# A change to a kernel

A Trainium2 kernel in raw Bass. Each change is traced through the code before it is run; then its result is given, and at the end why.

## The inputs

From the reference program:

~~~python
D_MODEL = 1024
BATCH = 1
SEQ = 1024
DEPTH = 2
CHUNK = 64
N_MIXERS = 3
HEAD_DIM = 64
ROPE_THETA = 10000.0
NORM_EPS = 1e-6
SWA_HEADS = D_MODEL // HEAD_DIM
SWA_KV_HEADS = SWA_HEADS // 8
SWA_GROUP = SWA_HEADS // SWA_KV_HEADS
SWA_WINDOW = 128
SWA_WINDOW_CHUNKS = SWA_WINDOW // CHUNK
SWA_KEYS = SWA_WINDOW_CHUNKS * CHUNK
SWA_Q_WIDTH = SWA_HEADS * HEAD_DIM
SWA_KV_WIDTH = SWA_KV_HEADS * HEAD_DIM
GMLP_BLOCK = 128
GMLP_WIDTH = 2 * D_MODEL
GMLP_GROUPS = 8
GMLP_GROUP_WIDTH = GMLP_WIDTH // GMLP_GROUPS
SB_HEADS = D_MODEL // HEAD_DIM
SB_BLOCK = 128
MLP_HIDDEN = 4 * D_MODEL
N_SWA_LAYERS = (DEPTH + N_MIXERS - 1) // N_MIXERS
N_GMLP_LAYERS = (DEPTH + N_MIXERS - 2) // N_MIXERS
N_SB_LAYERS = (DEPTH + N_MIXERS - 3) // N_MIXERS
MAX_POS_OFFSET = 4096
kernel_name = 'hybrid_chunk_causal_swa_gmlp_stickbreaking_trunk'
~~~

The reference program's inputs, by name, type and shape:

~~~text
x: float32 [1, 1024, 1024]
c: float32 [1, 1024]
positions: int32 [1, 1024]
norm1_gain: float32 [2, 1024]
norm2_gain: float32 [2, 1024]
mod_w: float32 [2, 1024, 6144]
mod_b: float32 [2, 6144]
swa_w_qkv: float32 [1, 1024, 1280]
swa_q_gain: float32 [1, 64]
swa_k_gain: float32 [1, 64]
swa_sinks: float32 [1, 16]
swa_w_o: float32 [1, 1024, 1024]
gmlp_w_uv: float32 [1, 1024, 4096]
gmlp_v_gain: float32 [1, 2048]
gmlp_w_s: float32 [1, 8, 128, 128]
gmlp_s_bias: float32 [1, 8, 128]
gmlp_w_o: float32 [1, 2048, 1024]
sb_w_qkv: float32 [0, 1024, 3072]
sb_w_o: float32 [0, 1024, 1024]
mlp_w1: float32 [2, 1024, 4096]
mlp_w2: float32 [2, 4096, 1024]
~~~

## The kernel

This version passes the check below. Parts that the changes do not touch are left out, as marked.

~~~python
import concourse.bass as bass
from concourse import mybir
from contextlib import ExitStack
D = 1024
S = 1024
P = 128
KC = D // P
HALF = 512
HEADS, KV, HD = 16, 2, 64
GROUP = HEADS // KV
CHUNK = 64
NCH = S // CHUNK
PAD = CHUNK
# ... lines 14 to 22 left out
PI = 3.1415925
TWO_PI = 6.283185307179586
LAG = 3
# ... lines 26 to 31 stand in the diff
U_MLP = [U_WO + 2 * KC, 0]
U_GV = U_MLP[0] + MLP_UNITS + KC
U_GU = U_GV + VCH
# ... lines 35 to 48 left out
SECOND = [U_WO + KC, U_GV - KC, U_MLP[1] - KC]
# ... lines 50 to 55 left out
def build(nc, x_in, c_in, pos_in, weights, mod_w, cols, mats, ws_in, bias_in, q_dram, v_dram, out):
# ... lines 57 to 61 left out
    with ctx:
        def sb(name, shape, dt=f32, where=ctx):
            return where.enter_context(nc.sbuf_tensor(name, shape, dt))
        def sem(name):
            return ctx.enter_context(nc.semaphore(name))
# ... lines 67 to 78 left out
        root = sb("root", [P, 4 * KC])
# ... lines 80 to 84 left out
        h_hi = sb("h_hi", [P, KC, S], f32r)
        h_lo = sb("h_lo", [P, KC, S], f32r)
        with ExitStack() as attn:
            kf = sb("kf", [P, PAD + S], f32, attn)
            vt = sb("vt", [P, PAD + S], f32, attn)
# ... lines 90 to 101 stand in the diff
        with ExitStack() as late:
            mod_late = sb("mod_late", [P, 2 * KC, S], where=late)
        with ExitStack() as gv:
# ... lines 105 to 123 left out
        pp = [ctx.enter_context(nc.psum_tensor(f"pp{i}", [P, S], f32)) for i in range(4)]
# ... lines 125 to 138 left out
        evac = [sem("evac0"), sem("evac1")]
# ... lines 140 to 146 left out
        mt_used = sem("mt_used")
# ... lines 148 to 154 left out
        q_rc, q_rb, q_bc, q_cs = sem("q_rc"), sem("q_rb"), sem("q_bc"), sem("q_cs")
        k_swap, k_roped, kf_in = sem("k_swap"), sem("k_roped"), sem("kf_in")
        q_turned = sem("q_turned")
# ... lines 158 to 164 stand in the diff
        pv_mm, o_hi, o_lo = (sem(n) for n in ("pv_mm", "o_hi", "o_lo"))
        sinks_in = sem("sinks_in")
        relu, hd_hi, hid = sem("relu"), sem("hd_hi"), sem("hid")
# ... lines 168 to 191 left out
        def score_tile(t):
            return (pp[0], pp[3])[t % 2][:, :].rearrange("p (a c) -> p a c", a=2)[:, :, 0:2 * (P + 1)].rearrange(
                "p a (b k) -> p a b k", b=2)
        def copied_by_vector(t):
            return t % 4 == 0
        def out_tokens(tile, u):
            quarter, n = u // (NCH // 2), 2 * (u % (NCH // 2))
# ... lines 199 to 224 left out
        def _(sp):
            sp.dma_start(cond[:, 0, :], c_in).then_inc(c_ld, 16)
            sp.dma_start(colt[:, :], cols).then_inc(const_in, 16)
            sp.dma_start(ones[:, :], mats[:, 1, :]).then_inc(const_in, 16)
            sp.dma_start(ident[:, :], mats[:, 0, :]).then_inc(const_in, 16)
            sp.dma_start(qa[:, 0, :].bitcast(i32), pos_in).then_inc(pos_s, 16)
            for i in range(4):
                sp.dma_start(x[:, 2 * i:2 * i + 2, :], x_in[:, 2 * i:2 * i + 2, :]).then_inc(x_ld[i], 16)
            for q in range(2 * KC):
                if q == KC:
                    for s in range(2):
                        sp.dma_start(w_raw[:, s, :, :], weights[(KC, 0)[s]]).then_inc(raw_in[s], 16)
                sp.dma_start(mod_first[:, q, :], mod_w[q]).then_inc(mf_in[q], 16)
            def load_block(pair, s, skip=0):
                sp.wait_ge(lo_done, pair * 2 + (s - 1))
                sp.dma_start(w_raw[:, s, :, :], weights[pair * 2 + (s + skip)]).then_inc(raw_in[s], 16)
            def load_down(layer, g, h, q):
                s = 1 - q % 2
                if q < 2:
                    sp.wait_ge(lo_done, mlp_pair(layer, g, h) * 2 + (4 + q))
                else:
                    sp.wait_ge(d_lo, phase(layer, g, h, 4 * DOWN_PAIRS, 4 * (q - 1) + 1))
                sp.dma_start(w_raw[:, s, :, :].rearrange("p (m c) f -> p m c f", m=2),
                             weights[bass.ds(g * 16 + (W_MLP[layer] + KC + 2 * q), 2), :, 4 * h:4 * h + 4, :]
                             .rearrange("m p c f -> p m c f")).then_inc(d_in[s], 16)
            def load_up(layer, g, h, r):
# ... lines 251 to 253 left out
                if r == 2:
                    sp.wait_ge(d_lo, phase(layer, g, h, 4 * DOWN_PAIRS, 1))
                elif r == 5:
                    sp.wait_ge(d_lo, phase(layer, g, h, 4 * DOWN_PAIRS, 4 * 3 + 1))
                else:
                    sp.wait_ge(lo_done, pair * 2 + (s - 1))
                sp.dma_start(w_raw[:, s, :, :],
                             weights[g * 16 + (W_MLP[layer] + n + KC * (n // KC))]).then_inc(raw_in[s], 16)
            def load_mlp(layer):
                sp.wait_ge(lo_done, U_MLP[layer] + 1)
                with sp.Fori(0, FAST) as g:
# ... lines 265 to 270 left out
                sp.wait_ge(d_lo, phase(layer, FAST, 0, 4 * DOWN_PAIRS, 1))
            def save_q(j):
                sp.wait_ge(q_cs, 2 * j + 2)
                for i in range(4):
                    head = 4 * (j // 2) + i
                    for part, src in ((0, oa), (1, ob)):
                        sp.dma_start(q_dram[:, j % 2, 32 * part:32 * part + 32, head, :].rearrange("n d t -> d n t"),
                                     src[32 * i:32 * i + 32, 1 - j % 2, :].rearrange("d (n t) -> d n t", t=CHUNK)).then_inc(q_out[j], 16)
            def load_query(u):
# ... lines 280 to 289 stand in the diff
            load_query(8)
            load_block(4, 1)
# ... lines 292 to 305 stand in the diff
            for t in range(NCH, STEPS):
                load_q(t)
            def load_blocks(first, last, skip):
                with sp.Fori(first, last) as pair:
# ... lines 310 to 319 left out
            for n in range(KC):
                sp.wait_ge(evac[n % 2], (UNITS - KC + n) // 2 + 1)
                sp.dma_start(out[n], x[:, n, :]).then_inc(saved, 16)
            sp.wait_ge(saved, 16 * KC)
        @block.gpsimd
        def _(pool):
            def split_lo(pair, s):
                pool.wait_ge(hi_done, pair * 2 + (s + 1))
                nc.gpsimd.tensor_tensor(out=w_lo[:, s, :, :], in0=w_raw[:, s, :, :],
                                        in1=w_hi[:, s, :, :].bitcast(f32), op=ALU.subtract).then_inc(lo_done, 1)
            nc.gpsimd.memset(kf[:, 0:PAD], 0.0).then_inc(pads, 1)
# ... lines 331 to 339 stand in the diff
                                        in1=small[:, b, 3, :].unsqueeze(2).to_broadcast([P, 4, P]),
                                        op=ALU.mult).then_inc(p_norm, 1)
# ... lines 342 to 347 stand in the diff
                a11, a12, a21, a22 = (raw_part(m, par, s) for m in range(2) for par in range(2))
                s1, s2, s4, s3 = (s_w[:, b, r, :, :] for r in range(4))
                pool.wait_ge(d_in[s], phase(layer, g, h, 32, 16 * (q // 2) + 16))
# ... lines 351 to 361 left out
            def mlp_weights(layer):
                with pool.Fori(0, FAST) as g:
                    for h in range(2):
                        pair = mlp_pair(layer, g, h)
                        split_lo(pair + 1, 0)
                        split_lo(pair + 1, 1)
                        split_lo(pair + 2, 0)
# ... lines 369 to 372 left out
                        split_lo(pair + 2, 1)
            def split_units(first, last):
                pool.wait_ge(lo_done, first * 2)
                with pool.Fori(first, last) as pair:
                    for s in range(2):
                        split_lo(pair, s)
            split_units(U_WO // 2 + 1, SECOND[0] // 2 + 1)
# ... lines 380 to 387 left out
        def _(act):
            def split_hi(pair, s):
                act.wait_ge(raw_in[s], pair * 16 + 16)
                if not static(pair) or pair:
                    act.wait_ge(gemm, pair * 2 + (s - 1))
                nc.scalar.activation(w_hi[:, s, :, :], w_raw[:, s, :, :], ACT.Copy).then_inc(hi_done, 1)
            def load_mod(q, slot):
                if not static(q) or q >= 2:
                    act.wait_ge(mt_used, q - 1)
# ... lines 397 to 412 left out
            def closing(pair0, n):
                def done(i, s, half):
                    pair = i + (pair0 + 4 * half)
                    split_hi(pair + 1, s)
                    act.wait_ge(evac[s], pair + 1)
# ... lines 418 to 438 left out
            nc.scalar.activation(cond[:, 1, :], cond[:, 0, :], ACT.Exp, scale=-1.0).then_inc(cexp, 1)
# ... lines 440 to 451 left out
            def head_roots(c, heads):
# ... lines 453 to 456 left out
                spread = tmp[:, 1, :].rearrange("p (b r h d) -> p b r h d", b=KC, h=heads, d=HD // 2)
                for r in range(4 // heads):
                    ins = nc.scalar.activation(spread[:, :, r, :, :],
                                               inv[:, 0:heads * KC].rearrange("p (b h) -> p b h", h=heads)
                                               .unsqueeze(3).to_broadcast([P, KC, heads, HD // 2]), ACT.Copy)
                ins.then_inc(q_rb, 1)
            def first_half(j):
                act.wait_ge(gemm, U_Q + 2 * j + 1)
                if j >= 2:
                    act.wait_ge(q_turned, j - 1)
                nc.scalar.activation(qa[:, 1 - j % 2, :], pp[1][:, :], ACT.Copy).then_inc(evac[1], 1)
                split_hi(j + 1, 1)
                act.wait_ge(evac[1], j + 1)
# ... lines 470 to 474 left out
            nc.scalar.activation(qa[:, 0, :], pp[0][:, :], ACT.Copy, scale=kgain).then_inc(evac[0], 1)
            split_hi(1, 0)
            act.wait_ge(evac[0], 1)
# ... lines 478 to 486 left out
            for j in range(4):
                slot = 1 - j % 2
                act.wait_ge(gemm, U_Q + 2 * j + 2)
                nc.scalar.activation(qb[:, slot, :], pp[0][:, :], ACT.Copy).then_inc(evac[0], 1)
                act.wait_ge(q_bc, j + 1)
                act.wait_ge(evac[0], j + 2)
                nc.scalar.activation(tmp[:, 1, :], qb[:, slot, :], ACT.Square).then_inc(q_sq, 1)
                split_hi(j + 2, 0)
                if j == 0:
                    act.wait_ge(k_roped, 2)
                    for g in range(KV):
                        for part in range(2):
                            act.dma_start(kf[64 * g + 32 * part:64 * g + 32 * part + 32, PAD:],
                                          oa[64 * part + 32 * g:64 * part + 32 * g + 32, 0, :]).then_inc(kf_in, 16)
                if j < 3:
                    load_mod(4 * j + 4, 0)
                    load_mod(4 * j + 5, 1)
                head_roots(j + 1, 4)
                if j < 3:
# ... lines 506 to 515 stand in the diff
            def exps(t):
                b = t % 4
                lo = PAD if t % NCH == 0 else 0
                sc = score_tile(t)
# ... lines 520 to 522 left out
                for r in range(4):
                    ins = nc.scalar.activation(pr[:, b, r, lo:], sc[:, r // 2, r % 2, lo:], ACT.Exp,
# ... lines 525 to 530 left out
                nc.scalar.activation(pt[:, t % 2, :], pp[1][:, columns_of(t % 2)], ACT.Copy).then_inc(p_cp[t % 2], 1)
            def out_high(u):
                act.wait_ge(pv_mm, u * 2 + 2)
                nc.scalar.activation(out_tokens(h_hi, u), out_bank(u), ACT.Copy).then_inc(o_hi, 1)
# ... lines 535 to 544 stand in the diff
                        act.wait_ge(gemm, (i + pair0) * 2 + (s + 1))
                        split_hi(i + (pair0 + 1), s)
            act.wait_ge(o_lo, NCH)
# ... lines 548 to 550 left out
            closing(U_WO // 2, 1)
# ... lines 552 to 572 left out
            def odd_high(layer, g, h, i):
                act.wait_ge(c_quad, pair_of(layer, g, h, i) * 2 + 2)
                act.wait_ge(evac[1], mlp_pair(layer, g, h) + (i + 1))
# ... lines 576 to 580 left out
            def mlp(layer):
# ... lines 582 to 585 left out
                with act.Fori(0, FAST) as g:
                    for h in range(2):
# ... lines 588 to 591 left out
                        split_hi(pair + 1, 0)
# ... lines 593 to 616 left out
                def up(i, s, tile):
# ... lines 618 to 626 left out
                    act.wait_ge(evac[s], pair + 1)
# ... lines 628 to 642 left out
            def v_unit(i, s):
# ... lines 644 to 649 left out
                nc.scalar.activation(tmp[:, s, :], pp[s][:, :], ACT.Gelu).then_inc(evac[s], 1)
# ... lines 651 to 680 left out
            for kb in range(2):
# ... lines 682 to 694 left out
                def gated(i, s, first=False, load=True):
# ... lines 696 to 703 left out
                    nc.scalar.activation(u_t[:, :], pp[s][:, :], ACT.Gelu).then_inc(evac[s], 1)
# ... lines 705 to 717 left out
        def _(dve):
# ... lines 719 to 728 left out
            def scale_add(tile, k, counter):
                V.scalar_tensor_tensor(out=mod_acc[:, :], in0=tile, scalar=cond[:, 2, bass.ds(k, 1)],
                                       in1=mod_acc[:, :], op0=ALU.mult, op1=ALU.add).then_inc(counter, 1)
            def mod_step(q, k, slot, loads):
                dve.wait_ge(mt_in[slot], loads * 16)
                if not static(q) or q:
                    dve.wait_ge(mt_used, q)
                scale_add(mod_t[:, slot, :], k, mt_used)
            def mod_part(part, tile=None):
                dve.wait_ge(mod_mm, part + 1)
                V.memset(mod_acc[:, :], 0.0).then_inc(acc_zero, 1)
                dve.wait_ge(acc_zero, part)
                V.tensor_reduce(out=col_sum[:, :], in_=(pp[3] if tile is None else tile)[:, :].rearrange("p (k c) -> p k c", c=P),
                                axis=X, op=ALU.add).then_inc(col_summed, 1)
                dve.wait_ge(col_summed, part + 1)
                V.tensor_tensor(out=mod[:, bass.ds(part, 1), :].rearrange("p a k -> p (a k)"),
                                in0=col_sum[:, :], in1=colt[:, bass.ds(part * KC + 4 * KC, KC)],
                                op=ALU.add).then_inc(mod_done, 1)
# ... lines 747 to 755 left out
            def norm(n):
                gains(n)
                dve.wait_ge(bc_done, 2)
                def scaled(k, s):
                    if not static(k) or k >= 2:
                        dve.wait_ge(h_done, k + (KC * n - 1))
                    V.scalar_tensor_tensor(out=tmp[:, s, :], in0=x[:, bass.ds(k, 1), :].rearrange("p a s -> p (a s)"),
                                           scalar=amp[:, n, bass.ds(k, 1)], in1=pp[2][:, :],
                                           op0=ALU.mult, op1=ALU.mult).then_inc(t_done, 1)
# ... lines 765 to 779 left out
            def closing(pair0, n, gate, late=False, first=None):
                def residual_half(i, s, half):
# ... lines 782 to 784 left out
                    V.scalar_tensor_tensor(out=xn, in0=pp[s][:, columns_of(half)], scalar=mod[:, gate, bass.ds(i * 2 + s, 1)],
                                           in1=xn, op0=ALU.mult, op1=ALU.add).then_inc(evac[s], 1)
# ... lines 787 to 792 left out
                def split_lo(u):
                    seq = pair0 * 2 + KC + u + 2
                    dve.wait_ge(hi_done, seq + 1)
                    dve.wait_ge(lo_done, seq)
                    V.tensor_tensor(out=w_lo[:, u % 2, :, :], in0=w_raw[:, u % 2, :, :],
                                    in1=w_hi[:, u % 2, :, :].bitcast(f32), op=ALU.subtract).then_inc(lo_done, 1)
# ... lines 799 to 808 left out
                def scaled(k, s, half):
                    if not static(k) or k >= 2:
                        dve.wait_ge(h_done, k + (split_count(n, half, 0) - 2))
                    V.scalar_tensor_tensor(out=tmp[:, s, columns_of(half)],
                                           in0=x[:, bass.ds(k, 1), columns_of(half)].rearrange("p a s -> p (a s)"),
                                           scalar=amp[:, n, bass.ds(k, 1)], in1=pp[2][:, columns_of(half)],
                                           op0=ALU.mult, op1=ALU.mult).then_inc(t_done, 1)
# ... lines 816 to 883 left out
            for part in range(2):
                acc = mod_acc[:, :] if part == 0 else tmp[:, 0, :]
                for k in range(KC):
# ... lines 887 to 890 left out
                    if k == 0:
                        V.tensor_scalar(acc, mod_first[:, q, :], cond[:, 2, 0:1], None, ALU.mult).then_inc(mf_used, 1)
                    else:
                        V.scalar_tensor_tensor(out=acc, in0=mod_first[:, q, :], scalar=cond[:, 2, k:k + 1],
                                               in1=acc, op0=ALU.mult, op1=ALU.add).then_inc(mf_used, 1)
# ... lines 896 to 907 left out
            own(V.tensor_scalar(sin[:, :], cos[:, :], inv_freq, None, ALU.mult))
            own(V.tensor_scalar(cos[:, :], sin[:, :], 1.0 / TWO_PI, MAGIC, ALU.mult, ALU.add))
            own(V.tensor_scalar(cos[:, :], cos[:, :], MAGIC, None, ALU.subtract))
            for part in (TWO_PI_1, TWO_PI_2, TWO_PI_3):
                own(V.scalar_tensor_tensor(out=sin[:, :], in0=cos[:, :], scalar=-part, in1=sin[:, :],
                                           op0=ALU.mult, op1=ALU.add))
            own(V.tensor_scalar(sin[:, :], sin[:, :], -PI, PI, ALU.max, ALU.min))
            own(V.scalar_tensor_tensor(out=cos[:, :], in0=sin[:, :], scalar=-1.0, in1=sin[:, :],
                                       op0=ALU.mult, op1=ALU.max))
            V.tensor_scalar(cos[:, :], cos[:, :], -1.0, PI / 2, ALU.mult, ALU.add).then_inc(angle, 1)
# ... lines 918 to 923 left out
            def head_reciprocals(c, heads):
                dve.wait_ge(q_sd, c + 1)
                V.reciprocal(inv[:, 0:heads * KC], root[:, 0:heads * KC]).then_inc(q_rc, 1)
# ... lines 927 to 930 left out
            own(V.tensor_tensor(out=oa[:, 0, :], in0=qa[:, 0, :], in1=cos[:, :], op=ALU.mult))
            own(V.tensor_tensor(out=qb[:, 0, :], in0=qb[:, 0, :], in1=sin[:, :], op=ALU.mult))
            for r, op in ((slice(0, 64), ALU.subtract), (slice(64, 128), ALU.add)):
                own(V.tensor_tensor(out=oa[r, 0, :], in0=oa[r, 0, :], in1=qb[r, 0, :], op=op))
            dve.wait_ge(q_bc, 1)
            V.tensor_tensor(out=oa[:, 0, :], in0=oa[:, 0, :], in1=pp[2][:, :], op=ALU.mult).then_inc(k_roped, 2)
            mods(2)
            def sinks(t, half):
# ... lines 939 to 951 stand in the diff
                turn(d, b, qgain_b, sin[:, :])
                own(V.tensor_tensor(out=c, in0=c, in1=d, op=ALU.subtract))
                head_reciprocals(j + 1, 4)
                turn(d, b, qgain_b, cos[:, :])
                turn(a, a, qgain_a, sin[:, :])
# ... lines 957 to 974 stand in the diff
                dve.wait_ge(p_exp, t + 1)
                if t >= 4:
                    dve.wait_ge(p_norm, t - 3)
# ... lines 978 to 980 left out
            def maxima(t):
                b = t % 4
                lo = PAD if t % NCH == 0 else 0
                sc = score_tile(t)
                dve.wait_ge(sc_mm, t + 1)
# ... lines 986 to 991 stand in the diff
            def probs_copy(t):
                dve.wait_ge(p_tr, t + 1)
                if t >= 2:
                    dve.wait_ge(pv_mm, t - 1)
                V.tensor_copy(pt[:, t % 2, :], pp[1][:, columns_of(t % 2)]).then_inc(p_cp[t % 2], 1)
            def out_low(u):
                dve.wait_ge(o_hi, u + 1)
                V.tensor_tensor(out=out_tokens(h_lo, u), in0=out_bank(u), in1=out_tokens(h_hi, u).bitcast(f32),
                                op=ALU.subtract).then_inc(o_lo, 1)
            for t in range(STEPS + 4):
                if t in (NCH, NCH + 1):
                    dve.wait_ge(p_exp, t - 1)
# ... lines 1004 to 1009 stand in the diff
                    probs_copy(t - 2)
                if t % 2 and t >= 5:
                    out_low((t - 1) // 2 - 2)
            def residual(pair0, gate):
                with dve.Fori(0, 4) as i:
                    for s in range(2):
                        xn = x[:, bass.ds(i * 2 + s, 1), :].rearrange("p a s -> p (a s)")
                        dve.wait_ge(gemm, (i + pair0) * 2 + (s + 1))
                        V.scalar_tensor_tensor(out=xn, in0=pp[s][:, :], scalar=mod[:, gate, bass.ds(i * 2 + s, 1)],
                                               in1=xn, op0=ALU.mult, op1=ALU.add).then_inc(evac[s], 1)
            own(V.memset(sumsq, 0.0))
            closing(U_WO // 2, 1, GATE1, late=True)
            def quad(layer, g, h, r, half, out, counter):
                s = r % 2
                src = pp[3] if r == 0 else pp[1 - s]
                V.scalar_tensor_tensor(out=out, in0=src[:, columns_of(half)], scalar=0.0, in1=tmp[:, s, columns_of(half)],
                                       op0=ALU.max, op1=ALU.mult).then_inc(counter, 1)
# ... lines 1027 to 1034 left out
            def even_unit(layer, g, h, i):
# ... lines 1036 to 1038 left out
                quad(layer, g, h, 2 * i, 1, tmp[:, 0, columns_of(1)], evac[0])
                dve.wait_ge(c_quad, pair_of(layer, g, h, i) * 2 + 1)
                dve.wait_ge(evac[0], mlp_pair(layer, g, h) + (i + 1))
# ... lines 1042 to 1044 left out
            def odd_unit(layer, g, h, i):
# ... lines 1046 to 1048 left out
                quad(layer, g, h, 2 * i + 1, 1, f32_of(i, C_B22), evac[1])
                dve.wait_ge(evac[1], mlp_pair(layer, g, h) + (i + 1))
# ... lines 1051 to 1060 left out
            def down_evacuate(layer, g, h, q):
                banks = (pp[q % 2][:, 0:HALF], pp[q % 2][:, HALF:], pp[2][:, columns_of(q % 2)])
                for t in range(PRODUCTS):
# ... lines 1064 to 1068 left out
                    V.scalar_tensor_tensor(out=xn, in0=banks[BANK[t]], scalar=mod[:, 6 * layer + GATE2, 2 * q + m:2 * q + m + 1],
                                           in1=xn, op0=ALU.mult, op1=ALU.add).then_inc(d_ev, 1)
            def mlp(layer):
# ... lines 1072 to 1089 left out
                def up(i, s, tile):
# ... lines 1091 to 1094 left out
                    V.scalar_tensor_tensor(out=tmp[:, s, :], in0=tile[:, :], scalar=0.0, in1=tmp[:, s, :],
                                           op0=ALU.max, op1=ALU.mult).then_inc(evac[s], 1)
# ... lines 1097 to 1132 left out
            V.scalar_tensor_tensor(out=vscale[:, 1, :], in0=vmean[:, :, 0], scalar=-1.0, in1=vscale[:, 0, :],
                                   op0=ALU.mult, op1=ALU.mult).then_inc(v_sc, 1)
# ... lines 1135 to 1142 left out
            for kb in range(2):
                def gated(i, s, more=True):
# ... lines 1145 to 1150 left out
                    V.scalar_tensor_tensor(out=mixed, in0=mixed, scalar=colt[:, bass.ds(c + vgain0, 1)],
                                           in1=bias[:, bass.ds(i, 1), :].to_broadcast([P, KC, P]),
                                           op0=ALU.mult, op1=ALU.add).then_inc(s_gain, 1)
                    dve.wait_ge(s_gain, c + 1)
                    dve.wait_ge(evac[s], pair + 1)
                    V.tensor_tensor(out=pp[2][:, :], in0=pp[2][:, :], in1=u_t[:, :], op=ALU.mult).then_inc(t_mul, 1)
# ... lines 1157 to 1173 left out
        def _(pe):
            T = nc.tensor
            def ready(pair, s):
                pe.wait_ge(lo_done, pair * 2 + (s + 1))
                if not static(pair) or pair:
                    pe.wait_ge(evac[s], pair)
# ... lines 1180 to 1188 left out
            def unit(pair, s, hi, lo, chunk_ready=None, hooks=None, halves=(0, 1), tile=None):
                ready(pair, s)
                for k in range(KC):
                    if chunk_ready:
                        pe.wait_ge(chunk_ready[0], chunk_ready[1] + k)
                    last = products(s, k, hi, lo, halves, tile)
                    if hooks and k in hooks:
                        hooks[k]()
                last.then_inc(gemm, 1)
            def normed_pair(pair):
                ready(pair, 0)
                ready(pair, 1)
                for k in range(KC + LAG):
                    if k < KC:
                        pe.wait_ge(h_done, k + 1)
                        last = products(0, k, h_hi, h_lo)
                        if k == KC - 1:
                            last.then_inc(gemm, 1)
                    if k >= LAG:
                        last = products(1, k - LAG, h_hi, h_lo)
                last.then_inc(gemm, 1)
            def closing(pair0, hi, lo, n, chunk_ready=None, after=None, columns=None, first=None, begun=False):
# ... lines 1211 to 1226 left out
                if columns:
                    pe.wait_ge(o_lo, NCH)
# ... lines 1229 to 1235 left out
            def opening_pair(pair, n, tiles=(None, None)):
                for s in range(2):
                    if tiles[0] is None:
                        ready(pair, s)
                    else:
                        pe.wait_ge(lo_done, pair * 2 + (s + 1))
                        if s == 1:
                            pe.wait_ge(evac[0], pair)
# ... lines 1244 to 1251 left out
                for k in range(KC + LAG):
# ... lines 1253 to 1257 left out
                    if k >= LAG:
                        last = products(1, k - LAG, h_hi, h_lo, (1,), tiles[1])
                last.then_inc(gemm, 1)
                if n == 1:
                    mod_columns(5, mf_used, 4 * KC, tile=pp[2])
            def mod_columns(part, counter, count, acc=None, tile=None):
                pe.wait_ge(counter, count)
                if part is not None:
                    pe.wait_ge(mod_done, part)
                acc = mod_acc[:, :] if acc is None else acc
                for k in range(KC):
                    last = T.transpose((pp[3] if tile is None else tile)[:, P * k:P * k + P], acc[:, P * k:P * k + P],
                                       ident[:, :])
                last.then_inc(mod_mm, 1)
            def token_sums(heads, select, counter):
                for b in range(KC):
                    last = T.matmul(pp[2][:, heads * b:heads * b + heads], tmp[:, 0, P * b:P * b + P], select,
                                    start=True, stop=True)
                last.then_inc(counter, 1)
            def spread(counter):
                for b in range(KC):
                    last = T.transpose(pp[2][:, P * b:P * b + P], tmp[:, 1, P * b:P * b + P], ident[:, :])
                last.then_inc(counter, 1)
            def token_squares(n, half):
                pe.wait_ge(ss_done, squares(n, half))
                for b in range(4):
                    last = T.matmul(pp[2][:, HALF * half + b:HALF * half + b + 1],
# ... lines 1285 to 1287 left out
            def spread_norm(n, half):
                pe.wait_ge(rb_done, 2 * n + half + 1)
                for b in range(4 * half, 4 * half + 4):
                    last = T.transpose(pp[2][:, P * b:P * b + P], mod_t[:, 0, P * b:P * b + P], ident[:, :])
# ... lines 1292 to 1295 left out
            mod_columns(0, mf_used, KC)
            for half in range(2):
                spread_norm(0, half)
            mod_columns(1, mf_used, 2 * KC, tmp[:, 0, :])
            def head_squares(c):
                if c == 0:
                    pe.wait_ge(q_sq, 1)
                else:
                    pe.wait_ge(q_sum, c)
                if c == 1:
                    pe.wait_ge(k_roped, 2)
                elif c:
                    pe.wait_ge(q_cs, 2 * (c - 1))
                token_sums(*((4, sel_q) if c else (KV, sel_k)), q_ss)
# ... lines 1310 to 1340 stand in the diff
                    pe.wait_ge(p_cp[t % 2], t // 2)
                for r in range(4):
                    at = HALF * (t % 2) + P * r
                    last = T.transpose(pp[1][:, at:at + P], pr[:, t % 4, r, 0:P], ident[:, :])
                last.then_inc(p_tr, 1)
            def mix(t):
# ... lines 1347 to 1350 left out
                at = HALF * (u % 2) + 2 * P * (t % 2)
                for g in range(KV):
                    rows = slice(HD * g, HD * g + HD)
# ... lines 1354 to 1364 stand in the diff
                for r in range(4):
                    n = 4 * j + r
                    last = T.transpose(pp[1][:, HALF * (j % 2) + P * r:HALF * (j % 2) + P * r + P],
# ... lines 1368 to 1377 stand in the diff
                    turn(t - 2)
                if t == STEPS - 1:
                    ready(U_WO // 2, 0)
                    pe.wait_ge(p_exp, STEPS - 1)
                    pe.wait_ge(o_lo, 3 * NCH // 4)
                if t >= STEPS - 1:
                    first = 2 * (t - (STEPS - 1))
                    for k in range(first, first + 2):
                        last = products(0, k, h_hi, h_lo, (0,))
                    if t == STEPS + 2:
                        last.then_inc(gemm, 1)
            pe.wait_ge(p_cp[0], STEPS // 2)
            closing(U_WO // 2, h_hi, h_lo, 1, begun=True, columns=lambda: mod_columns(4, mf_used, 3 * KC))
            def h_units(pair0, first, count=4):
                with pe.Fori(first, count) as i:
                    for s in range(2):
                        unit(i + pair0, s, h_hi, h_lo)
            def hid_units(pair0, hid0, after=None, close=None, hooks=None):
                if close:
                    closing(pair0, hid_hi, hid_lo, close, (hid, hid0 + 1), after, first=hooks)
                    return
                unit(pair0, 0, hid_hi, hid_lo, (hid, hid0 + 1), hooks=hooks)
                if after:
                    after()
                unit(pair0, 1, hid_hi, hid_lo)
                with pe.Fori(1, 4) as i:
                    for s in range(2):
                        unit(i + pair0, s, hid_hi, hid_lo)
            LOW_EVENT = {C_B11: 1, C_B21: 2, C_B22: 2, C_T1: 3, C_T3: 3, C_T2: 4, C_T4: 4}
            def down_products(layer, g, h, q):
                banks = (pp[q % 2][:, 0:HALF], pp[q % 2][:, HALF:], pp[2][:, columns_of(q % 2)])
                for t in range(PRODUCTS):
# ... lines 1410 to 1414 left out
                    if t == 0 and q < 2:
                        pe.wait_ge(evac[1 - q], mlp_pair(layer, g, h) + 2)
# ... lines 1417 to 1422 left out
                    for i in range(2):
                        slot, k = (1, 2 * t + i) if t < 4 else (0, 2 * (t - 4) + i)
                        for w, r in ((w_hi, c_hi), (w_hi, c_lo), (w_lo, c_hi)):
                            last = T.matmul(banks[BANK[t]], w[:, slot, k, :], r[:, i, OPERAND[t], :],
# ... lines 1427 to 1429 left out
            def mlp(layer):
# ... lines 1431 to 1435 left out
                with pe.Fori(0, FAST) as g:
                    for h in range(2):
# ... lines 1438 to 1440 left out
                        unit(pair + 2, 0, h_hi, h_lo, tile=pp[3],
                             hooks={5: lambda: gate_columns(g)} if h and layer == 0 else None)
# ... lines 1443 to 1452 left out
            def v_turn(c, s, pair):
                pe.wait_ge(evac[s], pair + 1)
# ... lines 1455 to 1485 left out
            for kb in range(2):
# ... lines 1487 to 1491 left out
                with pe.Fori(1, 4) as i:
                    for s in range(2):
                        unit(kb * KC + i + U_GU // 2, s, h_hi, h_lo,
                             hooks={4: lambda: blend(kb * KC + i * 2 + (s - 1), 1 - s, kb, i + (s - 1))})
                hid_units(kb * KC + (U_GU // 2 + 4), kb * KC + HID_G, close=3 if kb else None,
                          hooks={2: lambda: blend(kb * KC + 7, 1, kb, 3)})
            mlp(1)
def kernel(x, c, positions, norm1_gain, norm2_gain, mod_w, mod_b, swa_w_qkv, swa_q_gain, swa_k_gain,
# ... lines 1500 to 1531 left out
    sinks = np.repeat(f["sinks"][0].reshape(KV * 4, 2).T, CHUNK, axis=0)
# ... lines 1533 to 1553 left out
    q_dram = nc.dram_tensor("q_dram", (NCH, KV, HD, GROUP, CHUNK), mybir.dt.float32, kind="Internal").ap()
    v_dram = nc.dram_tensor("v_dram", (VCH, P, S), mybir.dt.float32, kind="Internal").ap()
    out = nc.dram_tensor("out", (KC, P, S), mybir.dt.float32, kind="ExternalOutput").ap()
    build(nc, q_dram=q_dram, v_dram=v_dram, out=out, **dram)
    got = run_bass_kernel_spmd(nc, [arrays], core_ids=[0]).results[0]["out"]
    return np.ascontiguousarray(got.reshape(D, S).T)[None]
~~~

## The check

Each version is built for the chip and then run in the instruction-level simulator with its race detector on. The run must end, and the outputs must be finite and agree with the reference within bounds. A version can fail by a data race, a semaphore race, a deadlock, NaN or inf, wrong values, a read of memory that it has not written, or a refusal by the build. The simulator fills memory that was never written with NaN and refuses most reads of bytes that still belong to an earlier tile. The race detector takes semaphore waits and drains, with what follows from them, as order. Queue order serves between TensorE's matmuls and transposes, except in the row-tile case below; on another engine it does not order a compute instruction's write after an earlier compute instruction's read, whatever the distance. It also counts as data races, when nothing orders them, two engines on one PSUM bank and 32-partition quadrant, reads included; two matmuls from different row tiles of one tiling mode into one bank and quadrant; and two Pool instructions in which different Q7 cores both read or both write the same 16 partitions, the cores being counted from each operand's start partition. A wait on an engine's compute instruction covers its earlier compute instructions. Most reads of SBUF or PSUM bytes last written under another tensor's name are refused, padding included.

## Change 1, to the kernel above

~~~diff
--- before.py
+++ after.py
@@ -26,6 +26,7 @@
 U_K, U_Q, U_V = 0, 1, KC + 1
 Q_ORDER = (0, 2, 1, 3)
 STEPS = 2 * NCH
+QSLOTS = 6
 U_WO = KC + 2
 FAST = MLP_GROUPS - 1
 MLP_UNITS = KC * FAST + 2 * KC
@@ -90,12 +91,12 @@
             v_s = sb("v_s", [P, NCH, P], f32, attn)
             oa = sb("oa", [P, 2, S], f32, attn)
             ob = sb("ob", [P, 2, S], f32, attn)
+            qf = sb("qf", [P, QSLOTS, 2 * P], f32, attn)
             with ExitStack() as rope:
                 cos = sb("cos", [P, S], f32, rope)
                 sin = sb("sin", [P, S], f32, rope)
                 qa = sb("qa", [P, 2, S], f32, rope)
                 qb = sb("qb", [P, 2, S], f32, rope)
-            qf = sb("qf", [P, 4, 2 * P], f32, attn)
             pr = sb("pr", [P, 4, 4, P + 1], f32, attn)
             pt = sb("pt", [P, 2, HALF], f32, attn)
             small = sb("small", [P, 4, 4, 4], f32, attn)
@@ -158,7 +159,7 @@
         q_out = [sem(f"q_out{j}") for j in range(4)]
         pads = sem("pads")
         v_tr, v_cp = sem("v_tr"), sem("v_cp")
-        qf_in = [sem(f"qf_in{i}") for i in range(4)]
+        qf_in = [sem(f"qf_in{i}") for i in range(QSLOTS)]
         sc_mm, p_max, p_exp, p_tot = sem("sc_mm"), sem("p_max"), sem("p_exp"), sem("p_tot")
         p_sum, p_norm, p_tr = sem("p_sum"), sem("p_norm"), sem("p_tr")
         p_cp = [sem("p_cp0"), sem("p_cp1")]
@@ -280,10 +281,11 @@
                 j, half = (u - U_Q) // 2, (u - U_Q) % 2
                 load_block(u // 2, u % 2, 2 * Q_ORDER[j] + half - u)
             def load_q(t):
-                if t >= 4:
-                    sp.wait_ge(sc_mm, t - 3)
+                if t >= QSLOTS:
+                    sp.wait_ge(sc_mm, t - (QSLOTS - 1))
                 heads = slice(4 * (t // NCH), 4 * (t // NCH) + 4)
-                sp.dma_start(qf[:, t % 4, :], q_dram[t % NCH, :, :, heads, :].rearrange("g d h t -> (g d) (h t)")).then_inc(qf_in[t % 4], 16)
+                sp.dma_start(qf[:, t % QSLOTS, :],
+                             q_dram[t % NCH, :, :, heads, :].rearrange("g d h t -> (g d) (h t)")).then_inc(qf_in[t % QSLOTS], 16)
             for u in range(2, 8):
                 load_query(u)
             save_q(0)
@@ -292,14 +294,13 @@
             save_q(1)
             for s in range(2):
                 load_block(5, s)
-            save_q(2)
             for j in range(2):
                 sp.wait_ge(q_out[j], 16 * 8)
-            sp.wait_ge(q_turned, 4)
-            for t in range(4):
+            for t in range(QSLOTS):
                 load_q(t)
+            save_q(2)
             save_q(3)
-            for t in range(4, NCH):
+            for t in range(QSLOTS, NCH):
                 load_q(t)
             for j in range(2, 4):
                 sp.wait_ge(q_out[j], 16 * 8)
@@ -331,9 +332,10 @@
             nc.gpsimd.memset(vt[:, 0:PAD], 0.0).then_inc(d_lo, 1)
             pool.wait_ge(pads, 1)
             pool.wait_ge(d_lo, 1)
-            with pool.Fori(0, U_WO // 2 + 1) as pair:
+            with pool.Fori(0, U_WO // 2) as pair:
                 for s in range(2):
                     split_lo(pair, s)
+            split_lo(U_WO // 2, 0)
             def normalise(t, b):
                 pool.wait_ge(p_sum, t + 1)
                 nc.gpsimd.tensor_tensor(out=pr[:, b, :, 0:P], in0=pr[:, b, :, 0:P],
@@ -342,6 +344,7 @@
             with pool.Fori(0, NCH // 2) as m:
                 for b in range(4):
                     normalise(m * 4 + b, b)
+            split_lo(U_WO // 2, 1)
             def down_sums(layer, g, h, q):
                 s, b = 1 - q % 2, q % 2
                 base = phase(layer, g, h, 4 * DOWN_PAIRS, 4 * q)
@@ -506,10 +509,10 @@
                     load_mod(4 * j + 6, 0)
                     load_mod(4 * j + 7, 1)
                     first_half(j + 1)
+            nc.scalar.activation(root[:, 0:1], root[:, 0:1], ACT.Exp)
             act.wait_ge(gemm, U_V + 1)
             nc.scalar.activation(vt[:, PAD:], pp[1][:, :], ACT.Copy).then_inc(evac[1], 1)
-            split_hi(5, 1)
-            for j in range(4):
+            def values(j):
                 act.wait_ge(v_tr, j + 1)
                 nc.scalar.activation(v_s[:, 4 * j:4 * j + 4, :],
                                      pp[1][:, columns_of(j % 2)].rearrange("p (n c) -> p n c", n=4), ACT.Copy).then_inc(v_cp, 1)
@@ -535,10 +538,15 @@
             for t in range(STEPS + 3):
                 if t < STEPS:
                     exps(t)
+                if t < 2:
+                    values(2 * t)
+                    values(2 * t + 1)
                 if 2 <= t < STEPS + 2 and not copied_by_vector(t - 2):
                     probs_copy(t - 2)
                 if t % 2 == 0 and t >= 4:
                     out_high(t // 2 - 2)
+                if t == STEPS - 1:
+                    split_hi(U_WO // 2, 1)
             def residual(pair0, count=4):
                 with act.Fori(0, count) as i:
                     for s in range(2):
@@ -939,13 +947,25 @@
                 V.tensor_copy(score_tile(t)[:, :, :, P:P + 1],
                               colt[:, sink0:sink0 + 8].rearrange("p (g a r k) -> p g a r k", g=KV, a=2, k=1)[:, :, half, :, :]
                               ).then_inc(sinks_in, 1)
+            def normed(j):
+                dve.wait_ge(q_turned, j + 1)
+                dve.wait_ge(q_bc, j + 2)
+                for part in (oa, ob):
+                    V.tensor_tensor(out=part[:, 1 - j % 2, :], in0=part[:, 1 - j % 2, :], in1=pp[2][:, :],
+                                    op=ALU.mult).then_inc(q_cs, 1)
             for j in range(4):
                 slot = 1 - j % 2
                 a, b, c, d = (t[:, slot, :] for t in (qa, qb, oa, ob))
                 def turn(out, src, gain, by):
                     own(V.scalar_tensor_tensor(out=out, in0=src, scalar=gain, in1=by, op0=ALU.mult, op1=ALU.mult))
+                if j == 3:
+                    mod_part(3)
                 dve.wait_ge(q_sq, 2 * j + 3)
                 V.tensor_tensor(out=tmp[:, 0, :], in0=tmp[:, 0, :], in1=tmp[:, 1, :], op=ALU.add).then_inc(q_sum, 1)
+                if j == 3:
+                    dve.wait_ge(evac[0], U_WO // 2)
+                    for t in range(2):
+                        sinks(t, 0)
                 if j:
                     dve.wait_ge(*((kf_in, 16 * 4) if j == 1 else (q_out[j - 2], 16 * 8)))
                 turn(c, a, qgain_a, cos[:, :])
@@ -957,18 +977,10 @@
                 V.tensor_tensor(out=d, in0=d, in1=a, op=ALU.add).then_inc(q_turned, 1)
                 if j == 1:
                     mod_part(2)
-                if j == 3:
-                    mod_part(3)
-                    dve.wait_ge(evac[0], U_WO // 2)
-                    for t in range(2):
-                        sinks(t, 0)
                 if j < 3:
                     mods(2)
-                dve.wait_ge(q_turned, j + 1)
-                dve.wait_ge(q_bc, j + 2)
-                V.tensor_tensor(out=c, in0=c, in1=pp[2][:, :], op=ALU.mult).then_inc(q_cs, 1)
-                V.tensor_tensor(out=d, in0=d, in1=pp[2][:, :], op=ALU.mult).then_inc(q_cs, 1)
                 if j < 3:
+                    normed(j)
                     mods(2)
             def sums(t):
                 b = t % 4
@@ -986,6 +998,8 @@
                 if lo:
                     if t:
                         dve.wait_ge(p_tr, t - 3)
+                    else:
+                        dve.wait_ge(q_turned, 4)
                     V.memset(pr[:, b, :, 0:lo], 0.0)
                 V.tensor_reduce(out=small[:, b, 0, :].rearrange("p (a b) -> p a b", a=2), in_=sc[:, :, :, lo:], axis=X,
                                 op=ALU.max, negate=True).then_inc(p_max, 1)
@@ -1004,6 +1018,8 @@
                     sinks(t, 1)
                 if t < STEPS:
                     maxima(t)
+                if t == 1:
+                    normed(3)
                 if 1 <= t < STEPS + 1:
                     sums(t - 1)
                 if 2 <= t < STEPS + 2 and copied_by_vector(t - 2):
@@ -1310,31 +1326,37 @@
             def head_spread(c):
                 pe.wait_ge(q_rb, c + 1)
                 spread(q_bc)
-            normed_pair(0)
-            unit(1, 0, h_hi, h_lo, hooks={3: lambda: head_squares(0)})
-            unit(1, 1, h_hi, h_lo, hooks={1: lambda: head_spread(0), 4: lambda: head_squares(1)})
-            for j in range(3):
-                unit(2 + j, 0, h_hi, h_lo, hooks={2: lambda: head_spread(j + 1)})
-                hooks = {4: lambda: head_squares(j + 2)}
-                if j == 0:
-                    hooks[2] = lambda: mod_columns(2, mt_used, KC)
-                if j == 2:
-                    hooks[2] = lambda: mod_columns(3, mt_used, 2 * KC)
-                unit(2 + j, 1, h_hi, h_lo, hooks=hooks)
-            head_spread(4)
             def scores(t):
-                pe.wait_ge(qf_in[t % 4], (t // 4) * 16 + 16)
+                pe.wait_ge(qf_in[t % QSLOTS], (t // QSLOTS) * 16 + 16)
                 if t >= 2:
                     pe.wait_ge(p_exp, t - 1)
+                if t == 0:
+                    pe.wait_ge(kf_in, 16 * 4)
+                    pe.wait_ge(pads, 1)
                 if t in (0, 1, NCH, NCH + 1):
                     pe.wait_ge(sinks_in, 2 * (t // NCH) + t % NCH + 1)
                 keys = slice(CHUNK * (t % NCH), CHUNK * (t % NCH) + P)
                 for r in range(2):
                     for g in range(KV):
                         rows = slice(HD * g, HD * g + HD)
-                        last = T.matmul(score_tile(t)[:, g, r, 0:P], qf[rows, t % 4, P * r:P * r + P], kf[rows, keys],
+                        last = T.matmul(score_tile(t)[:, g, r, 0:P], qf[rows, t % QSLOTS, P * r:P * r + P], kf[rows, keys],
                                         start=True, stop=True)
                 last.then_inc(sc_mm, 1)
+            normed_pair(0)
+            unit(1, 0, h_hi, h_lo, hooks={3: lambda: head_squares(0)})
+            unit(1, 1, h_hi, h_lo, hooks={1: lambda: head_spread(0), 4: lambda: head_squares(1)})
+            for j in range(3):
+                hooks = {2: lambda: head_spread(j + 1)}
+                if j == 2:
+                    hooks[7] = lambda: mod_columns(3, mt_used, 2 * KC)
+                unit(2 + j, 0, h_hi, h_lo, hooks=hooks)
+                hooks = {4: lambda: head_squares(j + 2)}
+                if j == 0:
+                    hooks[2] = lambda: mod_columns(2, mt_used, KC)
+                unit(2 + j, 1, h_hi, h_lo, hooks=hooks)
+            scores(0)
+            scores(1)
+            head_spread(4)
             def turn(t):
                 pe.wait_ge(p_norm, t + 1)
                 if t >= 2:
@@ -1354,11 +1376,8 @@
                     last = T.matmul(pp[2][rows, at:at + 2 * P], v_s[:, t % NCH, rows], pt[:, t % 2, 2 * P * g:2 * P * g + 2 * P],
                                     start=True, stop=True)
                 last.then_inc(pv_mm, 1)
-            pe.wait_ge(kf_in, 16 * 4)
+            pe.wait_ge(evac[1], U_V // 2 + 1)
             pe.wait_ge(d_lo, 1)
-            pe.wait_ge(pads, 1)
-            scores(0)
-            pe.wait_ge(evac[1], U_V // 2 + 1)
             for j in range(4):
                 if j >= 2:
                     pe.wait_ge(v_cp, j - 1)
@@ -1368,10 +1387,12 @@
                                        vt[:, CHUNK * n:CHUNK * n + P], ident[:, :])
                 last.then_inc(v_tr, 1)
             for t in range(STEPS + 3):
-                if t + 1 < STEPS:
+                if 1 <= t < STEPS - 1:
                     scores(t + 1)
                 if t == 2:
                     pe.wait_ge(v_cp, 4)
+                if t == 3:
+                    pe.wait_ge(q_cs, 8)
                 if 3 <= t < STEPS + 3:
                     mix(t - 3)
                 if 2 <= t < STEPS + 2:
~~~

### Trace

1. The diff, in order.
- `QSLOTS = 6`. `qf` grows from 4 to 6 slots and moves ahead of `rope`. `pr`, `pt` and `small` now lie over `cos`, `sin` and `qa`. `qf_in` has six semaphores.
- `load_q` works modulo 6. SP loads t=0..5 before `save_q(2)` and drops `q_turned` 4.
- Pool does pair 5 slot 0 before the normalise loop and slot 1 after it.
- ACT adds an Exp on `root[:, 0:1]`, moves the value copies into t=0,1, and moves `split_hi(5, 1)` to t=31.
- DVE: `normed(j)` is split out and `normed(3)` goes to t=1. `mod_part(3)` and the sinks go early in j=3. `maxima(0)` gains a `q_turned` wait.
- PE: `scores(0)` and `scores(1)` precede `head_spread(4)`. `mod_columns(3)` moves to hook 7 of unit(4,0). A `q_cs` 8 wait precedes `mix(0)`.

2. Layout. From the start of `attn`: kf 4352, vt 4352, v_s 8192, oa 8192, ob 8192 give 33280 B, and qf 6144 gives 39424. The rope tensors take 24576, for a peak of 64000. `mod_late` takes 16*4096 = 65536 at the same start, so this peak is not a new maximum. `qf` no longer shares bytes with rope, which makes the dropped SP wait unnecessary for it.

3. New overlays, relative to rope: cos 0..4096, sin ..8192, qa ..16384. `pr` is 0..8256, `pt` ..12352, `small` ..12608. Could `maxima(0)` overwrite live `cos`? It executes `dve.wait_ge(q_turned, 4)` before the memset of `pr` slot 0, and the last read of cos, sin and qa is at or before the add that increments `q_turned`. `normed(3)` touches only oa, ob and pp[2]. ACT's Squares of qa are covered by DVE's `q_sq` wait of 9. ACT's exps follow maxima through the score and maximum chain; the exact wait is left out, but ACT must consume the maxima. The first 64 bytes of qa slot 0, under `pr` slot 3, and `pt` and `small` are written later still.

4. `qf` ring. t=6 waits `sc_mm` 1, so scores(0) has finished with slot 0; t=17 waits 12, so scores(11), slot 5, is finished; t=31 waits 26, so scores(25), slot 1, is finished. PE waits for `(t // 6) * 16 + 16`: 16 for t=5, 32 for t=6, 96 for t=31. Each slot has one DMA in flight, so the Trainium skill's warning (DMA: Bandwidth & Descriptors) about two DMAs sharing one semaphore is respected.

5. DRAM q. Loads t=0..5 read heads 0:4, which `save_q(0)` and `save_q(1)` write. SP waits `q_out[0]` and `q_out[1]` at 128 = 4*2*16. `save_q(2)` and `save_q(3)` write heads 4:8, and loads from t=16 follow the `q_out[2..3]` waits.

6. Does PE block itself at scores(0)? It needs kf_in 64, issued in ACT's j=0; pads 1; qf_in[0], which needs q_cs 4 and block loads at lo_done 9 and 10; and sinks_in 1. The sinks need DVE j=3: `mod_part(3)` (mod_mm 4), q_sq 9, q_sum, evac[0] 5. All these come from unit(4,0) or earlier. None needs `head_spread(4)`.

7. Hook 7 of unit(4,0) waits for mt_used 16. DVE reaches that after normed(2), which needs q_bc 4. That is `head_spread(3)`, hook 2 of the same unit, emitted first. ACT's j=2 issues loads 14 and 15 before it waits for gemm 9. The earlier `mods` calls in left-out lines must supply the first four steps; ACT numbers its tiles through 15, consistent with 16. The gemm increment sits on the k=7 product, so ACT may read pp[0] while PE transposes into pp[3]: different banks. Unit(4,1) hook 4 needs q_sum 4, after `mod_part(3)`, whose mod_mm 4 is already issued. No cycle.

8. PSUM under the early scores. pp[0]: ACT's copy gives evac[0]=5, DVE waits for it before `sinks(0,0)`, and PE waits for sinks_in. pp[3]: `mod_part(3)` reads it, then waits col_summed 4, so the sink write follows that read; scores(1) waits sinks_in 2. The two K=64 row tiles of a score go to different banks by `g`. ACT may be reading pp[1] for vt, which no score touches; the transposes still wait evac[1] 5.

9. kf on scores(0): `kf_in` 64 and `pads` 1 now sit inside scores for t==0. `d_lo` 1 stays before the vt transposes. No removed wait is lost.

10. pp[2]: `head_spread(4)` follows head_squares(4), which waited q_cs 6, so normed(2) has read. normed(3) waits q_bc 5 and raises q_cs to 8. PE waits q_cs 8 before mix(0), the next pp[2] writer. DVE reaches normed(3) after maxima(1), needing sc_mm 2, already issued. scores(6) needs `save_q(3)`, which needs q_cs 8: DVE has that at t=1, while PE reaches scores(6) at t=5.

11. Value copies: ACT order is exps(0), values(0), values(1), exps(1), values(2), values(3). PE's third vt transpose waits v_cp 1. exps(0) needs only maxima(0), and exps(1) only maxima(1); both depend on scores already issued. turn(0) in pp[1] follows v_cp 4. The loop now issues scores(2) at t=1 and scores(31) at t=30, each score once.

12. Pair 5 slot 1. ACT's `split_hi(5, 1)` waits raw_in[1] 96 and gemm 10, both past, and makes hi_done 12 at t=31. Pool's split_lo after 32 normalises makes lo_done 12. Does the tail need it sooner? PE's t=31 products use slot 0 with lo_done 11, made before the normalise loop. SP's pair 6 slot 1 load waits lo_done 12, so w_raw is kept. `split_units(6, ..)` also waits 12. Increment order on hi_done and lo_done is unchanged.

13. The Exp on `root[:, 0:1]` is a table warm-up. DVE read `root` in head_reciprocals(4,4), and head_roots must await q_rc to read `inv`; that line is left out, but q_rc 5 also implies the Sqrt write landed. Its input is a head norm, so Exp should be finite, and its value has no printed consumer. ACT's later writes to `root` come after PE waited evac[1] 5, which covers it.

14. Mod weights over attn come after o_lo 16 as far as printed; by then all score, transpose and q_out reads are ordered. The `closing` bodies are left out.

15. Weighing: no failure was found. The riskiest new access is `maxima(0)` and what follows writing `pr` over `cos` and `sin`, closed by `dve.wait_ge(q_turned, 4)`. Next is mix(0) over pp[2], closed by `pe.wait_ge(q_cs, 8)`. The residual risk lies in left-out lines. The forecast is that the version passes.

Verdict before the run: it passes the check (chance of passing: 85 in 100).

### Result

The version passed the check. It also gave the right result on a Trainium2 chip.

## Why change 1 passed

A near version deadlocked:

~~~text
DeadlockException: Deadlock detected!
simulate(): machine quiescent with 34 timeline(s) still parked — deadlock:
  core 0 I-135: parked on SemWait { wait: SyncWait { sync_type: semaphore, id: 157, ant_name: Some("q_cs"), wait_mode: sem_ge_imm, wait_value: Some(8), wait_reg: None }, receive_overhead_ns: 0 }
  core 0 I-1589: parked on SemWait { wait: SyncWait { sync_type: semaphore, id: 176, ant_name: Some("p_max"), wait_mode: sem_ge_imm, wait_value: Some(1), wait_reg: None }, receive_overhead_ns: 8 }
[cut]
~~~

From that version to this one:

~~~diff
--- before.py
+++ after.py
@@ -1355,4 +1355,6 @@
                     hooks[2] = lambda: mod_columns(2, mt_used, KC)
                 unit(2 + j, 1, h_hi, h_lo, hooks=hooks)
+            scores(0)
+            scores(1)
             head_spread(4)
             def turn(t):
~~~

The change starts the score pipeline ahead of the loop, which now runs `scores(t + 1)` only for `1 <= t < STEPS - 1`, that is scores 2 to 31. The calls `scores(0)` and `scores(1)` before `head_spread(4)` are therefore the only source of the first two `sc_mm` increments.

The near version differs only by lacking these two calls. DVE's `maxima(0)` then waits for `sc_mm` 1 and never raises `p_max`. I-1589, parked on `p_max` 1, is likely ACT's `exps(0)`. DVE never reaches `normed(3)` at t == 1, so `q_cs` stays at 6. I-135, parked on `q_cs` 8, is likely SP's `save_q(3)`, whose wait is `2 * j + 2`. ACT also never reaches `values(0)`, so PE's third value transpose lacks `v_cp` 1 and PE cannot get as far as `scores(2)`.

The rule comes from the code and the message: a wait needs an increment that some issued instruction makes. The calls also cause no cycle of their own: `mod_columns(3, mt_used, 2 * KC)` sits at hook 7 of unit(4,0), before them, so `mod_part(3)` and the sinks can finish.

The trace in hindsight. The forecast was right. Step 11 decided it: the loop starts at scores(2), ends at scores(31), and each score is issued once. Steps 6, 7 and 10 rule out a cycle through the sinks and `normed(3)`.

Step 7 is false in "The earlier `mods` calls in left-out lines must supply the first four steps": the `mods(2)` printed after `k_roped` supplies two of them, and 2 + 3 * 4 = 14 of the 16 are printed if `mods(2)` means two steps. Only two remain for left-out lines.

Steps 3, 7, 13 and 14 rest partly on left-out lines. The pass settles for the checker the doubts about the wait before `exps`, the `root` write and the `mods` count; the right result on the chip is one observation besides.

To carry over. When a software pipeline's first iterations are moved out in front of its loop, check that the hoisted calls and the new loop bounds together issue every index exactly once. Then check that each hoisted call's waits are met by work that does not depend on later instructions of the same engine.
